# A change to a kernel

A Trainium2 kernel in Tile. Each change is traced through the code before it is run; then its result is given, and at the end why.

## The inputs

From the reference program:

~~~python
D_MODEL = 2048
BATCH = 1
SEQ = 256
DEPTH = 2
N_A_LAYERS = DEPTH // 2
N_B_LAYERS = DEPTH - N_A_LAYERS
CONV_WIDTH = 31
N_HEADS = 16
HEAD_DIM = D_MODEL // N_HEADS
D_FF = -(-(8 * D_MODEL) // (3 * 256)) * 256
BRANCHES = ((128, 1), (512, 4), (2048, 16))
BLOCK = 128
RMS_EPS = 1e-6
LN_EPS = 1e-5
kernel_name = "yoco_conformer_dilated_alibi"
_drawn_inputs = setup_inputs
def setup_inputs(seed: int = 0) -> dict:
    key = jax.random.key(seed)
    ks = jax.random.split(key, 24)
    D, F, W = D_MODEL, D_FF, CONV_WIDTH
    def dense(k, shape, fan_in):
        return jax.random.normal(k, shape, jnp.float32) * (fan_in ** -0.5)
    def gain(k, shape):
        return 1.0 + 0.02 * jax.random.normal(k, shape, jnp.float32)
    def bias(k, shape):
        return 0.02 * jax.random.normal(k, shape, jnp.float32)
    return {
        "x": jax.random.normal(ks[0], (BATCH, SEQ, D), jnp.float32),
        "a_norm_g": gain(ks[1], (N_A_LAYERS, D)),
        "conv_w1": dense(ks[2], (N_A_LAYERS, D, 2 * D), D),
        "conv_b1": bias(ks[3], (N_A_LAYERS, 2 * D)),
        "conv_dw": dense(ks[4], (N_A_LAYERS, W, D), W),
        "conv_dw_b": bias(ks[5], (N_A_LAYERS, D)),
        "conv_ln_g": gain(ks[6], (N_A_LAYERS, D)),
        "conv_ln_b": bias(ks[7], (N_A_LAYERS, D)),
        "conv_w2": dense(ks[8], (N_A_LAYERS, D, D), D),
        "conv_b2": bias(ks[9], (N_A_LAYERS, D)),
        "kv_norm_g": gain(ks[10], (D,)),
        "w_k": dense(ks[11], (D, D), D),
        "w_v": dense(ks[12], (D, D), D),
        "b_norm_g": gain(ks[13], (N_B_LAYERS, D)),
        "w_q": dense(ks[14], (N_B_LAYERS, D, D), D),
        "w_o": dense(ks[15], (N_B_LAYERS, D, D), D),
        "ffn_norm_g": gain(ks[16], (DEPTH, D)),
        "ffn_w_gate": dense(ks[17], (DEPTH, D, F), D),
        "ffn_w_up": dense(ks[18], (DEPTH, D, F), D),
        "ffn_w_down": dense(ks[19], (DEPTH, F, D), F),
        "final_norm_g": gain(ks[20], (D,)),
    }
def setup_inputs(seed=0):
    import zlib
    import numpy as np
    out = dict(_drawn_inputs(seed))
    spreads = {}
    factors = {'a_norm_g': 3.868,
     'conv_b1': 3.753,
     'conv_ln_g': 3.528,
     'conv_ln_b': 4.124,
     'kv_norm_g': 7.289,
     'b_norm_g': 8.0,
     'ffn_norm_g': 3.105,
     'final_norm_g': 2.864}
    for name, (base, spread) in spreads.items():
        noise = np.random.default_rng([zlib.crc32(name.encode()), seed]).standard_normal(out[name].shape)
        drawn = base * np.exp(spread * noise) if base else spread * noise
        out[name] = __import__('jax').numpy.asarray(drawn.astype(out[name].dtype))
    for name, factor in factors.items():
        out[name] = (out[name] * factor).astype(out[name].dtype)
    return out
~~~

## The kernel

This version passes the check below. Parts that the changes do not touch are left out, as marked.

~~~python
from contextlib import ExitStack, contextmanager, nullcontext
import numpy as np
import concourse.bass as bass
import concourse.tile as tile
from concourse import mybir
from concourse._compat import with_exitstack
F32 = mybir.dt.float32
F32R = mybir.dt.float32r
AF = mybir.ActivationFunctionType
ALU = mybir.AluOpType
AX = mybir.AxisListType
PSUM = bass.MemoryType.PSUM
P = 128
D = 2048
S = 256
DT = D // P
F = 5632
FT = F // P
NH = 16
TAPS = 31
PAD = TAPS - 1
RMS_EPS = 1e-6
LN_EPS = 1e-5
SCALE = P ** -0.5
SLOPES = [2.0 ** (-8.0 * (h + 1) / NH) for h in range(NH)]
BRANCHES = ((128, 1), (512, 4), (2048, 16))
GK, NB = 4, 256
GKV, NBV = 2, 512
RAW, AHEAD = 3, 2
NATIVE = 4
TAPS_OF = [(6, 0)] * 14 + [(6, 6), (3, 13)]
GLU_BEHIND = {j: 5 for j in range(8, 15)} | {15: 13}
GATED = 15
SUMS = 7
SUMS_X = 2 * SUMS
ITEMS_0 = "nnnnnnSnSnSnSnSnSnSnnn", "nnSnSnSnSnSnSnSnSnSnnn"
ITEMS_1 = "nnnnnnSnSnSnSnSnSnSnnn", "nnSnSnSnSnSnSnSnSnnnnn"
SUMS_D = ITEMS_0[1].count("S")
SUMS_FF = 4
LATE = 4
ITEMS_FF = "nnS0S1S0S1"
LAST_FF = "nnSnSnSn"
ITEMS_KV = "nnnnSnSn", "nnS0S1S0S1", "nnS0S1S0S1", "nnSnSnSn"
ASIDE_KV = (), (0, 2), (1, 2), (1, 2)
SUMS_KV = 4
ITEMS_O = "nnnnSnSn", "nnSnSnSn"
SUMS_O, REST_O = 3, (0, 1)
ITEMS_2 = "nnnnnnnn", "nnSnSnSn"
SUMS_2, REST_2 = 3, (0, 1)
_VEC = {}
_NV = 0
for _n, _w in (("a_g", DT), ("b1", 2 * DT), ("dw", DT * TAPS), ("dw_b", DT), ("ln_g", DT), ("ln_b", DT),
               ("kv_g", DT), ("b_g", DT), ("f0_g", DT), ("f1_g", DT), ("eps", 2)):
    _VEC[_n] = _NV
    _NV += _w
C_ONES, C_ID, C_DIST, C_CNT = 0, P, 2 * P, 5 * P
_NC = 8 * P
def _constants():
    c = np.zeros((P, _NC), np.float32)
    c[:, C_ONES:C_ONES + P] = 1.0 / D
    c[:, C_ID:C_ID + P] = np.eye(P, dtype=np.float32)
    p = np.arange(P)[:, None]
    k = np.arange(P)[None, :]
    for i, (qo, ko) in enumerate(((0, 0), (P, 0), (P, P))):
        dist = (p + qo) - (k + ko)
        cnt = np.zeros((P, P), np.float32)
        for window, dil in BRANCHES:
            cnt += (dist >= 0) & (dist % dil == 0) & (dist <= window)
        c[:, C_DIST + i * P:C_DIST + (i + 1) * P] = np.where(cnt > 0, dist, 1e30)
        c[:, C_CNT + i * P:C_CNT + (i + 1) * P] = cnt
    return c
FIRST, LINE = 16512, 512
def _up(n, k):
    return -(-n // k) * k
def _bc(ap, n):
    return ap.unsqueeze(1).broadcast_to([ap.shape[0], n, ap.shape[1]])
@with_exitstack
def trunk(ctx: ExitStack, tc: tile.TileContext, xT, xN, b2, vec, const, w1, w2, wk, wv, wq, wo, wg0, wu0, wd0, wg1, wu1, wd1, fing, out):
    nc = tc.nc
    fp = ctx.enter_context(tc.tile_pool(name="fp", bufs=1))
    vecs = fp.tile([P, _NV], F32, name="vecs")
    small = {n: [fp.tile([P, 8], F32, name=f"{n}{i}") for i in range(k)] for n, k in (("table", 2), ("rstdn", 1), ("den", 3), ("m", 2), ("ss", 2))}
    turn = dict.fromkeys(small, 0)
    used_b = _up(4 * _NV, 32) + 32 * sum(map(len, small.values()))
    fp.tile([P, (_up(FIRST + used_b, LINE) - FIRST - used_b) // 4], F32, name="fill")
    def little(name, n):
        i = turn[name]
        turn[name] = (i + 1) % len(small[name])
        return small[name][i][:, 0:n]
    cp = ctx.enter_context(tc.tile_pool(name="cp", bufs=1))
    rp = ctx.enter_context(tc.tile_pool(name="rp", bufs=1))
    wp = ctx.enter_context(tc.tile_pool(name="wp", bufs=1))
    sp = ctx.enter_context(tc.tile_pool(name="sp", bufs=2))
    cst = cp.tile([P, _NC], F32, name="cst")
# ... lines 95 to 100 left out
    def v(name, i, n=1):
        o = _VEC[name] + i
        return vecs[:, o:o + n]
    hT = rp.tile([P, DT, S], F32, name="hT")
    class Joined:
        def __init__(self):
            self.parts = []
        def add(self, tile, n):
            first = sum(k for _, k in self.parts)
            self.parts.append((tile, n))
            return first
        def __getitem__(self, key):
            k = key[1]
            at = k.start if isinstance(k, slice) else k
            for tile, n in self.parts:
                if at < n:
                    break
                at -= n
            return tile[(key[0], slice(at, at + k.stop - k.start) if isinstance(k, slice) else at, *key[2:])]
    def new_x(pool, name, n=DT):
        return pool.tile([P, n, 2, S], F32R, name=name)
    def joined_x():
        x = Joined()
        x.add(new_x(rp, "x", SUMS_X), SUMS_X)
        x.add(new_x(rp, "xrest", DT - SUMS_X), DT - SUMS_X)
        return x
# ... lines 127 to 129 left out
    def plan(w, u, kt_n, gk=GK):
        blocks.extend((w, u, g, gk) for g in range(kt_n // gk))
    def ff_items(c):
        return "n" * (D // NBV * 2) if not c else LAST_FF if c == F // NBV - 1 else ITEMS_FF
    def pairs_of(items, n_sums):
        n = n_sums if "S" in items else 0
        return iter(range(n)), iter(range(items.count("S"), len(items.replace("1", ""))))
    def plan_two(a, b, items, n_sums, n_rest, outer=(), slots=(0,), home=None):
        sums, plain = pairs_of(items, n_sums)
# ... lines 139 to 143 left out
        for item in items[2:len(items) - n_rest]:
# ... lines 145 to 152 left out
            else:
                k = next(plain)
                blocks.extend((*w, k, GKV) for w in ab)
        rest = list(plain)
        assert len(rest) == n_rest and next(sums, None) is None
        blocks.extend((*w, k, GKV) for w in ab for k in rest)
    TURNS = ((0, 0), (1, 0), (0, 1), (1, 1), (0, 2), (0, 3), (1, 2), (1, 3))
    blocks.extend((w1, u, g, GK) for u, g in TURNS)
    for u in range(2, DT):
        plan(w1, u, DT)
    for pair, items in enumerate(ITEMS_2):
        plan_two((w2, 2 * pair), (w2, 2 * pair + 1), items, items.count("S"), REST_2[pair])
    for wg, wu, wd in ((wg0, wu0, wd0), (wg1, wu1, wd1)):
        for c in range(F // NBV):
            plan_two((wg, c), (wu, c), ff_items(c), ff_items(c).count("S"), 0, (1, 2) if c > 1 else (), (0, 1) if c < F // NBV - 1 else (0,))
        for half, items in enumerate(ITEMS_1 if wd is wd1 else ITEMS_0):
            plan_two((wd, 2 * half), (wd, 2 * half + 1), items, items.count("S"), 3)
        if wd is wd0:
            for pair, items in enumerate(ITEMS_KV):
                w, c = (wv, wk)[pair // 2], pair % 2 * 2
# ... lines 173 to 185 left out
    def in_order(eng):
        with tc.issue_after(last_split[eng]) if eng in last_split else nullcontext():
            made = []
            yield made
        last_split[eng] = made[-1].ins
    def load_sums(n, w, slot):
        m = next((m for m in range(n, len(all_sums)) if all_sums[m][3] == slot), None)
        if m is None or all_sums[m][4] is not w:
            return
        a, b, k = all_sums[m][0:3]
        src = [w[c, k].rearrange("p (k n) -> p k n", k=GKV) for w, c in (a, b)]
        four = places[2 + slot]
        nc.gpsimd.dma_start(four[:, 0:4:3, :], src[0])
        nc.gpsimd.dma_start(four[:, 1:3, :], src[1])
    def load_first_sums(w, four, t13, t24, *more):
        places[:] = t13, t24, four, *more
        load_sums(next(n for n, s in enumerate(all_sums) if s[0][0] is w), w, 0)
    waiting = []
    anchor = []
    def beside():
        def low(hi, lo, raw):
            with in_order("POOL") as made:
                made.append(nc.gpsimd.tensor_tensor(out=lo, in0=raw, in1=hi.bitcast(F32), op=ALU.subtract))
            tc.add_manual_dep(made[-1].ins, (anchor.pop() if anchor else last_split["DVE"]).name,
                              mybir.DependencyInfo(mybir.DependencyClass.Sync, mybir.DependencyReason.DATA), reason="beside")
        while waiting:
            low(*waiting.pop())
    def split(hi, lo, raw, here=True):
        with in_order("ACT") as made:
            made.append(nc.scalar.copy(hi, raw))
        if not here:
            waiting.append((hi, lo, raw))
            if anchor:
                beside()
            return
        with in_order("DVE") as made:
            made.append(nc.vector.tensor_tensor(out=lo, in0=raw, in1=hi.bitcast(F32), op=ALU.subtract))
    def emit_sums(n, q, _):
        hi, lo = (wp.tile([P, GKV, NBV], F32R, name=n, bufs=AHEAD + 2) for n in ("whi", "wlo"))
# ... lines 225 to 227 left out
        def less(o, a, b):
            with in_order("DVE") as made:
                made.append(nc.vector.tensor_tensor(out=o, in0=a, in1=b, op=ALU.subtract))
# ... lines 231 to 243 left out
    def emit_block():
# ... lines 245 to 248 left out
        w, u, g, gk = blocks[i]
        natural = any(w is a for a in (wg0, wu0, wd0, wg1, wu1, wd1, wv, wk, wo))
        shape = [P, gk, GK * NB // gk]
        native = NATIVE if g == 0 and w is w1 else 0
# ... lines 253 to 255 left out
        if native:
            raw = conv_pool[0].tile(shape, F32, name="rawn", bufs=2)
        else:
            raw = wp.tile(shape, F32, name="raw", bufs=RAW)
        hi = lo = None
        if native < gk:
            hi = wp.tile(shape, F32R, name="whi", bufs=AHEAD + 2)
            lo = wp.tile(shape, F32R, name="wlo", bufs=AHEAD + 2)
# ... lines 264 to 284 left out
    def next_block(w, u, g, ahead=AHEAD):
        i = used[0]
        used[0] += 1
        assert blocks[i][0] is w and blocks[i][1:3] == (u, g)
        while len(ready) < min(len(blocks), i + 1 + ahead):
            emit_block()
        return ready[i]
    queue = []
    def later(n, fn):
        queue.append([n, fn])
    def tick():
        for e in queue:
            e[0] -= 1
        for e in [e for e in queue if e[0] < 0]:
            queue.remove(e)
            e[1]()
    def flush():
        while queue:
            tick()
    one = ctx.enter_context(tc.tile_pool(name="one", bufs=1, space=PSUM))
# ... lines 305 to 310 left out
        def wide():
            for k, hi, _, m in tiles:
                nc.tensor.matmul(bk[:, m, :, :], hi, x[:, k, :, :], start=k == 0, stop=k == kt_n - 1 and turned, skip_group_check=True)
        def narrow():
            for k, _, lo, m in tiles:
                nc.tensor.matmul(bk[:, m, 0, :], lo, x[:, k, 0, :], start=False, stop=k == kt_n - 1 and not turned, skip_group_check=True)
# ... lines 317 to 319 left out
    def bank2():
        return psum[-1].tile([P, 2, 2, S], F32, name="pp", bufs=2)
    def aux(shape):
        return psum[-1].tile(shape, F32, name="aux", bufs=3 if len(psum) > 1 else 5)
    def project(w, u, kt_n, x):
        bk = bank2()
        n = kt_n // GK
        for g in range(0, n, 2):
            parts = [next_block(w, u, q)[1:] for q in range(g, min(g + 2, n))]
            group(bk, x, parts, g * GK, kt_n)
            for _ in parts:
                tick()
        return bk
    def project_mixed(w, units, x, xf):
        bks = [aux([P, 2, S]) if i else psum[-1].tile([P, 2, S], F32, name="pp", bufs=2) for i in range(len(units))]
# ... lines 335 to 355 left out
    def nat(jobs, stop=False):
        for o, xs, hi, _, start in jobs:
            nc.tensor.matmul(o, xs[0], hi, start=start, stop=False, skip_group_check=True)
        for o, xs, hi, _, start in jobs:
            nc.tensor.matmul(o, xs[1], hi, start=False, stop=False, skip_group_check=True)
        last = {id(o): n for n, (o, *_) in enumerate(jobs)}
        for n, (o, xs, _, lo, _) in enumerate(jobs):
            nc.tensor.matmul(o, xs[0], lo, start=False, stop=stop and last[id(o)] == n, skip_group_check=True)
    def tokens(x, kt, t):
        return [x[:, kt, i, t * P:(t + 1) * P] for i in range(2)]
    def collect(bk, pool, name, bufs):
        t = pool.tile([P, 2, S], F32, name=name, bufs=bufs)
        nc.scalar.copy(t, bk[:, :, 1, :])
        nc.vector.tensor_tensor(out=t, in0=bk[:, :, 0, :], in1=t, op=ALU.add)
        return t
    def split_scaled(x, i, g, h=None):
        h = hT[:, i, :] if h is None else h
        nc.scalar.activation(x[:, i, 0, :], h, AF.Identity, scale=g)
        nc.vector.scalar_tensor_tensor(out=x[:, i, 1, :], in0=h, scalar=g, in1=x[:, i, 0, :].bitcast(F32),
                                       op0=ALU.mult, op1=ALU.subtract)
    def table(func, ins):
        with tc.issue_after(ins):
            nc.scalar.activation(little("table", 1), ones[:, 0:1], func)
    class Norm:
        def __init__(self):
            self.acc = sp.tile([P, 2, S], F32, name="sqacc", bufs=1)
            self.n = 0
        def add(self, pair, square=nc.scalar, add=nc.gpsimd):
            sq = sp.tile([P, 2, S], F32, name="sq") if self.n else self.acc
            if square is nc.scalar:
                nc.scalar.activation(sq, pair, AF.Square)
            else:
                square.tensor_tensor(out=sq, in0=pair, in1=pair, op=ALU.mult)
            if self.n:
                add.tensor_tensor(out=self.acc, in0=self.acc, in1=sq, op=ALU.add)
            self.n += 1
        def rstd(self):
            st = aux([P, S])
            for i in range(2):
                nc.tensor.matmul(st, ones, self.acc[:, i, :], start=i == 0, stop=i == 1)
            r = sp.tile([P, S], F32, name="rstd")
            nc.scalar.activation(r, st, AF.Sqrt, bias=rms_eps)
            nc.vector.reciprocal(r, r)
            self.r = r
        def rstd_nat(self, bank=None):
            st = aux([P, 2]) if bank is None else bank()[:, 0, 0, 0:2]
            for t in range(2):
                for i in range(2):
                    nc.tensor.matmul(st[:, t:t + 1], self.acc[:, i, t * P:(t + 1) * P], ones[:, 0:1], start=i == 0, stop=i == 1)
            r = little("rstdn", 2)
            nc.scalar.activation(r, st, AF.Sqrt, bias=rms_eps)
            nc.vector.reciprocal(r, r)
            self.rn = r
    def first_banks():
        b = [aux([P, NBV]) for _ in range(3)]
        return [b[0], b[2]], [b[1], one.tile([P, NBV], F32, name="b", tag="one")]
    def second_banks():
        b = [[a[:, i, :, :].rearrange("p a b -> p (a b)") for i in range(2)] for a in (bank2(), bank2())]
        return [[b[i][t] for i in range(2)] for t in range(2)]
    def wide(a):
        return a.rearrange("p (a b) -> p a b", b=P)
    def sum_up(sums, u, two, h, d, order=None):
        order = order or (lambda eng: nullcontext([]))
        h, d = h.rearrange("p (a b) -> p a b", b=S), wide(d)
        two = two.bitcast(F32)
        def op(out, a, b, op):
            with order("DVE") as made:
                made.append(nc.vector.tensor_tensor(out=out, in0=a, in1=b, op=op))
        op(h, two[:, :, 0, :], two[:, :, 1, :], ALU.add)
        a11, a21, a12, a22 = (h[:, j, t * P:(t + 1) * P] for j in range(2) for t in range(2))
        op(d[:, 0, :], a21, a22, ALU.add)
        op(d[:, 1, :], d[:, 0, :], a11, ALU.subtract)
        op(d[:, 2, :], a11, a21, ALU.subtract)
        op(d[:, 3, :], a12, d[:, 1, :], ALU.subtract)
        at = 0
        for tile, n in sums[u].parts if isinstance(sums[u], Joined) else [(sums[u], 4)]:
            hi, lo = (tile[:, :, i, :] for i in range(2))
            with order("ACT") as made:
                made.append(nc.scalar.copy(hi, d[:, at:at + n, :]))
            op(lo, d[:, at:at + n, :], hi.bitcast(F32), ALU.subtract)
            at += n
# ... lines 437 to 442 left out
        def plain(i, k, stop, ts=(0, 1), parts=None, bank=None, first=False):
            hi, lo = parts or next_block(*ab[i], k)[1:]
            nat([(cs[t][i] if bank is None else bank, tokens(act, k * GKV + j, t), hi[:, j, :], lo[:, j, :], (first or not begun[i]) and j == 0)
                 for j in range(GKV) for t in ts], stop)
            begun[i] = True
# ... lines 448 to 483 left out
    def places_of(tile, n):
        return [tile[:, k] for k in range(n)]
    def down_sums(hid):
        sums = places_of(rp.tile([P, SUMS, 4, 2, P], F32R, name="sums", tag="x"), SUMS)
        quarters = hid.parts[0][0]
        sums.append(quarters[:, 0:8:2, :, P:S])
        apart = Joined()
        apart.add(quarters[:, 8:14:2, :, P:S], 3)
        apart.add(sp.tile([P, 1, 2, P], F32R, name="apart", tag="sqacc", bufs=1), 1)
        sums.append(apart)
        return sums
    def behind(late):
        if not late:
            return None
        at = dict(last_split)
        @contextmanager
        def order(eng):
            with tc.issue_after(at[eng]):
                yield []
        return order
    def combine_into(q, ps, order=None):
        p1, p5, p6, p7 = ps
        order = order or (lambda eng: nullcontext([]))
        with order("ACT") as made:
            made.append(nc.scalar.copy(q[0][0], p1))
        for o, p, i in ((q[0][1], p6, q[0][0]), (q[1][0], p7, q[0][1]), (q[1][1], p5, q[1][0]), (q[0][1], p5, q[0][1])):
            with order("DVE") as made:
                made.append(nc.vector.tensor_tensor(out=o, in0=p, in1=i, op=ALU.add))
    def residual_of(c, t):
        return hT[:, 4 * c:4 * c + 4, t * P:(t + 1) * P]
    def turn_over(c, t, b):
        for a in range(4):
            nc.tensor.transpose(wide(b)[:, a, :], hT[:, 4 * c + a, t * P:(t + 1) * P], ident)
        nc.scalar.copy(residual_of(c, t), wide(b))
    def plus(o, p):
        return nc.vector.tensor_tensor(out=o, in0=p, in1=o, op=ALU.add).ins
    def combine(half, ps):
        r = [[residual_of(2 * half + i, t) for i in range(2)] for t in range(2)]
        p1, p5, p6, p7 = (wide(p) for p in ps)
        u2, u3 = (wide(room("sq")) for _ in range(2))
        nc.scalar.copy(u2, p1)
        plus(r[0][0], p1)
        plus(u2, p6)
        nc.vector.tensor_tensor(out=u3, in0=p7, in1=u2, op=ALU.add)
        plus(r[0][1], p5)
        plus(r[1][1], p5)
        for o, a in ((r[0][1], u2), (r[1][0], u3), (r[1][1], u3)):
            plus(o, a)
    def room(name):
        return sp.tile([P, 2, S], F32, name=name).rearrange("p a b -> p (a b)")
    def piece(scratch, c):
        return hT[:, 4 * c:4 * c + 4, :].rearrange("p a b -> p (a b)"), scratch[:, c * 4 * S:(c + 1) * 4 * S]
    silu = []
    def sets(n):
        return (first_banks, second_banks)[::1 if n % 2 == 0 else -1]
    def turn_tiles(c, j, b):
        b = b.rearrange("p (a b) -> p a b", b=S)
        for a in range(2):
            for t in range(2):
                nc.tensor.transpose(b[:, a, t * P:(t + 1) * P], residual_of(c, t)[:, 2 * j + a, :], ident)
        return b
    def copied(c, banks):
        for j, b in enumerate(banks):
            nc.scalar.copy(hT[:, 4 * c + 2 * j:4 * c + 2 * j + 2, :], b.rearrange("p (a b) -> p a b", b=S))
    def turned_over(c, banks):
        for j, b in enumerate(banks):
            turn_tiles(c, j, b)
        copied(c, banks)
    def x_of(nx, c, banks, g):
        for j, b in enumerate([turn_tiles(c, j, b) for j, b in enumerate(banks)]):
            for a in range(2):
                split_scaled(nx, 4 * c + 2 * j + a, g(4 * c + 2 * j + a), b[:, a, :])
    class Tokens:
        def __init__(self):
            self.ss = [little("ss", 8) for _ in range(2)]
        def add(self, c, t):
            junk = wide(room("sq"))
            nc.scalar.activation(junk, residual_of(c, t), AF.Square, accum_out=self.ss[t][:, c:c + 1])
        def rstd_nat(self, _=None):
            r = little("rstdn", 2)
            for t in range(2):
                nc.vector.tensor_reduce(out=r[:, t:t + 1], in_=self.ss[t][:, 0:D // NBV], axis=AX.X, op=ALU.add)
            nc.scalar.activation(r, r, AF.Sqrt, scale=1.0 / D, bias=rms_eps)
            nc.vector.reciprocal(r, r)
            self.rn = r
        def rstd(self):
            st = aux([P, S])
            for t in range(2):
                a = sp.tile([P, 2, S], F32, name="sq")[:, 0, 0:P]
                nc.vector.tensor_scalar(out=a, in0=ones, scalar1=self.rn[:, t:t + 1], scalar2=float(D), op0=ALU.mult, op1=ALU.mult)
                nc.tensor.matmul(st[:, t * P:(t + 1) * P], a, ident, start=True, stop=True)
            self.r = sp.tile([P, S], F32, name="rstd")
            nc.scalar.copy(self.r, st)
    def out_tokens(w, items, rests, act, sums, g, first):
        nx = joined_x()
        norm = Tokens()
        for pair in range(2):
            cs_set, ps_set = sets(first + pair)
            cs = cs_set()
            rest, plain = two_blocks((w, 2 * pair), (w, 2 * pair + 1), items[pair], items[pair].count("S"), rests[pair], act, sums, cs,
                                     ps_set, lambda ps: combine(pair, ps))
            for i in range(2):
                for u in rest:
                    plain(i, u, u == rest[-1])
                    tick()
                c = 2 * pair + i
# ... lines 590 to 594 left out
    def ffn_hidden(ff, scratch, wg, wu, x, norm, by_tokens, first):
        nonlocal hT
        hid = Joined()
        hid.add(new_x(ff, "hid", FT - 2 * LATE), FT - 2 * LATE)
        early = ff.tile([P, 4, NBV], F32, name="early", tag="early")
        rooms = ff.tile([P, 2, 2, NBV], F32, name="rooms", tag="late")
        sums = places_of(ff.tile([P, SUMS_FF - 1, 4, 2, P], F32R, name="xsums", tag="t8"), SUMS_FF - 1)
        apart = Joined()
        apart.add(x.parts[0][0][:, 0:2 * SUMS_FF - 2:2, :, P:S], SUMS_FF - 1)
        apart.add(sp.tile([P, 1, 2, P], F32R, name="apart", tag="sqacc", bufs=1), 1)
        sums.append(apart)
        later(2, lambda: norm.rstd_nat(bank2))
        for k in range(SUMS_FF):
            later(3 + 3 * k + k // 3, lambda k=k: sum_up(sums, k, x[:, 2 * k:2 * k + 2, :, :], room("sq"), room("sq")))
        for n in range(2 * D // NBV):
            if not by_tokens:
# ... lines 611 to 614 left out
        def keep():
            work = rp.tile([P, 8, NBV], F32, name="work", tag="hT")
            q.extend([work[:, 4 + 2 * t + i, :] for i in range(2)] for t in range(2))
            here.append(work[:, 0:4, :])
# ... lines 619 to 633 left out
            def product():
                for t in range(2):
                    (g, u), r = q[t], norm.rn[:, t:t + 1]
                    with in_order("DVE") as made:
                        made.append(nc.vector.scalar_tensor_tensor(out=u, in0=u if summed else cs[t][1], scalar=r, in1=cs[t][0] if summed else g, op0=ALU.mult, op1=ALU.mult))
            product()
        def combined(c, ps):
            if c < F // NBV - 1:
                anchor[:] = [last_split["DVE"]]
            combine_into(q, ps, in_order)
        def turned(c, cs):
            if c >= F // NBV - 2:
                hid.add(ff.tile([P, LATE, 2, S], F32R, name="hidlate", tag="early" if c < F // NBV - 1 else "late"), LATE)
            for i in range(2):
                b = cs[1][i].rearrange("p (a b) -> p a b", b=S)
                for a in range(2):
                    for t in range(2):
                        nc.tensor.transpose(b[:, a, t * P:(t + 1) * P], wide(q[t][1])[:, 2 * i + a, :], ident)
                o = hid[:, 4 * c + 2 * i:4 * c + 2 * i + 2, :, :]
                nc.scalar.copy(o[:, :, 0, :], b)
                nc.vector.tensor_tensor(out=o[:, :, 1, :], in0=b, in1=o[:, :, 0, :].bitcast(F32), op=ALU.subtract)
        for c in range(F // NBV):
# ... lines 656 to 660 left out
            if c == 0:
                load_first_sums(wg, here[0], rooms[:, 0, :, :], rooms[:, 1, :, :], early)
                load_sums(next(n for n, s in enumerate(all_sums) if s[0][0] is wg), wg, 1)
            hidden(c, cs, "S" in items)
            later(2, lambda c=c, cs=cs: turned(c, cs))
        return hid
    def residual_back(n, scratch, eng=None):
        def room_again():
            nonlocal hT
            hT = rp.tile([P, DT, S], F32, name="hT", tag="hT")
        later(n, room_again)
        for c in range(D // NBV):
            later(n + 3 * c, lambda c=c: (eng or nc.gpsimd).dma_start(*piece(scratch, c)))
    x = joined_x()
    norm = Norm()
    with tc.tile_pool(name="cv", bufs=1) as cv, tc.tile_pool(name="cvu", bufs=1) as cvu:
        conv_psum = ExitStack()
        psum.append(conv_psum.enter_context(tc.tile_pool(name="psc", bufs=1, space=PSUM)))
        conv_pool.append(cv)
        cT = cv.tile([P, DT, S], F32, name="cT")
        xf = cv.tile([P, NATIVE, S], F32, name="xf")
        diag = cv.tile([P, sum(n for _, n in TAPS_OF), P], F32, name="diag", tag="z")
        up = cvu.tile([P, DT, PAD + S], F32, name="up")
# ... lines 684 to 686 left out
        zeros = cv.tile([P, S], F32, name="gate", bufs=2)
# ... lines 688 to 691 left out
        def load_x(kt, n):
            nc.sync.dma_start(hT[:, kt:kt + n, :], xT[:, kt:kt + n, :])
            for j in range(kt, kt + n):
                if j < NATIVE:
                    nc.vector.tensor_scalar(out=xf[:, j, :], in0=hT[:, j, :], scalar1=v("a_g", j), scalar2=None, op0=ALU.mult)
                else:
                    split_scaled(x, j, v("a_g", j))
        def x_loaded():
            nc.sync.dma_start(cst, const)
            nc.sync.dma_start(vecs[:, 3 * DT:], vec[:, 3 * DT:])
            for j in range(0, DT, 2):
                norm.add(hT[:, j:j + 2, :], *((nc.gpsimd, nc.gpsimd) if j < 4 else (nc.scalar, nc.vector)))
        shift = None
        tap_made = [[] for _ in range(DT)]
        def glu(bk, halves, j):
            def times_r(part, r, k):
                with tc.issue_after(tap_made[j - 1][k]) if j in GLU_BEHIND else nullcontext():
                    nc.vector.tensor_tensor(out=part, in0=part, in1=r, op=ALU.mult)
# ... lines 710 to 714 left out
            gate = cv.tile([P, S], F32, name="gate", bufs=2)
# ... lines 716 to 722 left out
        def set_diag(i):
            j, k = on_diag[i]
            nc.scalar.activation(diag[:, i, :], ident, AF.Copy, scale=v("dw", j * TAPS + k))
        def conv(j):
# ... lines 727 to 729 left out
            if j == DT - 1:
                acc.append(psum[-1].tile([P, 2, S], F32, name="pp", bufs=2)[:, 0, :])
# ... lines 732 to 735 left out
            def tap(k):
                return up[:, j, k:k + S], v("dw", j * TAPS + k)
            def on_pe(lo, hi):
                for k in range(lo, hi):
                    nc.tensor.matmul(pe_acc, diag[:, on_diag.index((j, k)), :], tap(k)[0], start=k == 0, stop=k == n_pe - 1)
            def on_vector(k, i):
                win, w = tap(k)
                if i < 2 and not (i and begun) and (j < DT - 1 or i or not 1):
                    made = nc.scalar.activation(acc[i], win, AF.Copy, scale=w)
                    if j == DT - 1:
                        last_first[:] = [made.ins]
                elif i == 0:
                    tap_made[j].append(nc.vector.tensor_scalar(out=acc[0], in0=win, scalar1=w, scalar2=None, op0=ALU.mult).ins)
                else:
                    tap_made[j].append(nc.vector.scalar_tensor_tensor(out=acc[i % 2], in0=win, scalar=w, in1=acc[i % 2], op0=ALU.mult, op1=ALU.add).ins)
            def products(lo, hi):
                for k in range(lo, hi):
                    if k % 4 == 0:
                        parts.append(cv.tile([P, 4, S], F32, name="prod", bufs=3))
# ... lines 755 to 797 left out
        def set_shift():
            nonlocal shift
            st = aux([P, S])
            nc.tensor.matmul(st, ones, cT[:, 0, :], start=True, stop=True)
            shift = cv.tile([P, S], F32, name="shift")
            nc.scalar.activation(shift, st, AF.Copy, scale=float(DT))
        last_product = []
        last_first = []
        st = one.tile([P, 2, S], F32, name="st", tag="one")
        sqa = []
        tok = []
        def stats(j):
            if j in (0, DT - 2, DT - 1):
                sq = cv.tile([P, S], F32, name=f"sq{j}", bufs=1)
                nc.scalar.activation(sq, cT[:, j, :], AF.Square)
                sqa.append(sq)
            else:
                sq = cv.tile([P, S], F32, name="sq", bufs=2)
                nc.scalar.activation(sq, cT[:, j, :], AF.Square)
                nc.gpsimd.tensor_tensor(out=sqa[0], in0=sqa[0], in1=sq, op=ALU.add)
            with tc.issue_after(by_token(1, sq, stop=True)) if j == DT - 1 else nullcontext():
                made = nc.tensor.matmul(st[:, 0, :], ones, cT[:, j, :], start=j == 0, stop=j == DT - 1, skip_group_check=True)
            if j == DT - 2:
                part = cv.tile([P, S], F32, name="part", tag="sq", bufs=2)
# ... lines 822 to 825 left out
        def by_token(i, a, b=ones, start=False, stop=False):
            for t in range(2):
                made = nc.tensor.matmul(tok[i][:, t:t + 1], a[:, t * P:(t + 1) * P], b[:, 0:1], start=start and t == 0,
                                        stop=stop and t == 1, skip_group_check=True)
            return made.ins
        def kept_busy(n, ins, bank):
            for _ in range(n):
                with tc.issue_after(ins):
                    ins = nc.tensor.matmul(bank, ones, cst[:, 0:S], start=True, stop=True).ins
        for j in range(DT):
            if j == 9:
                hT = rp.tile([P, DT, S], F32, name="hT", tag="hT")
# ... lines 838 to 868 left out
        tok.extend((psum[-1].tile([P, 2, S], F32, name="pp", bufs=2)[:, 0, 0:2], aux([P, 2])))
# ... lines 870 to 878 left out
        psum.append(ctx.enter_context(tc.tile_pool(name="ps", bufs=1, space=PSUM)))
        still = bank2()[:, 0, 0, :]
        kept_busy(1, last_stat, still)
        z = cv.tile([P, DT, 2, S], F32R, name="z", tag="z")
        mu = cv.tile([P, S], F32, name="mu", tag="sq", bufs=2)
        mv, var, root = little("m", 2), little("m", 2), little("rstdn", 2)
        turned = cv.tile([P, 2, P], F32, name="turned", tag="shift")
        rt = aux([P, S])
        rs = sp.tile([P, S], F32, name="rstd")
        spare = cvu.tile([P, DT * (PAD + S)], F32, name="spare", tag="up")
        four, *pieces = (spare[:, a * NBV:b * NBV].rearrange("p (k n) -> p k n", n=NBV) for a, b in ((0, 4), (4, 6), (6, 8)))
        sums = [cv.tile([P, 4, 2, P], F32R, name="zsums", tag="prod", bufs=3) for _ in range(SUMS_2)]
        def centred(j, n, eng, m):
            c2 = cT[:, j:j + n, :]
            return eng.tensor_tensor(out=c2, in0=c2, in1=_bc(m, n), op=ALU.subtract)
        def scaled(j, n, r):
            c2 = cT[:, j:j + n, :]
            nc.vector.tensor_tensor(out=c2, in0=c2, in1=_bc(r, n), op=ALU.mult)
            for q in range(j, j + n):
                nc.scalar.activation(cT[:, q, :], cT[:, q, :], AF.Silu, bias=v("ln_b", q), scale=v("ln_g", q))
        def parted(j, n, step=2):
            for i in range(j, j + n, step):
                nc.vector.tensor_copy(z[:, i:i + step, 0, :], cT[:, i:i + step, :])
            for i in range(j, j + n, step):
                hi, lo = (z[:, i:i + step, m, :] for m in range(2))
                made = nc.vector.tensor_tensor(out=lo, in0=cT[:, i:i + step, :], in1=hi.bitcast(F32), op=ALU.subtract)
            return made
        with tc.manual_schedule(engines={mybir.EngineType.Activation, mybir.EngineType.DVE, mybir.EngineType.Pool}):
            nc.vector.tensor_copy(mv, mean)
            nc.vector.tensor_tensor(out=var, in0=mv, in1=mv, op=ALU.mult)
            nc.vector.tensor_tensor(out=var, in0=square, in1=var, op=ALU.subtract)
            nc.scalar.activation(root, var, AF.Sqrt, bias=ln_eps)
            nc.vector.reciprocal(root, root)
            for t in range(2):
                nc.vector.tensor_scalar(out=turned[:, t, :], in0=ident, scalar1=root[:, t:t + 1], scalar2=float(D), op0=ALU.mult, op1=ALU.mult)
                last_stat = nc.tensor.matmul(rt[:, t * P:(t + 1) * P], ones, turned[:, t, :], start=True, stop=True).ins
            kept_busy(3, last_stat, still)
            nc.scalar.copy(mu, st[:, 0, :])
            for j in range(2):
                centred(j, 1, nc.vector, st[:, 0, :])
                scaled(j, 1, rt)
            for j in (2, 4):
                centred(j, 2, nc.gpsimd, mu)
            parted(0, 2, 1)
            scaled(2, 2, rt)
            nc.vector.tensor_copy(rs, rt)
            begun = parted(2, 2).ins
            emit_block()
        def prepared(j):
            with tc.issue_after(begun):
                if j > 4:
                    centred(j, 2, nc.vector, mu)
                scaled(j, 2, rs)
                parted(j, 2)
        for j in range(4, DT, 2):
            later(max(0, j - 6), lambda j=j: prepared(j))
        for k in range(SUMS_2):
            later((11, 14, 17)[k], lambda k=k: sum_up(sums, k, z[:, 2 * k:2 * k + 2, :, :], room("sq"), room("sq")))
        later(12, lambda: load_first_sums(w2, four, *pieces))
        x, norm = out_tokens(w2, ITEMS_2, REST_2, z, sums, "f0_g", 0)
    kept = ctx.enter_context(tc.tile_pool(name="kept", bufs=2, space=bass.MemoryType.DRAM))
    with tc.tile_pool(name="ff", bufs=1) as ff:
        scratch = kept.tile([P, DT * S], F32, name="residual")
        hid = ffn_hidden(ff, scratch, wg0, wu0, x, norm, True, 0)
        buf = ff.tile([P, 6, NBV], F32, name="t", tag="t8")
        sums = down_sums(hid)
        rest = rp.tile([P, 2, NBV], F32, name="rest", tag="xrest")
        residual_back(8, scratch)
        kept_h = kept.tile([P, DT * S], F32, name="residual")
        later(6, lambda: load_first_sums(wd0, buf[:, 0:4, :], buf[:, 4:6, :], rest))
        for u in range(SUMS_D):
            later((1, 2, 4, 5, 7, 18, 24, 70, 82)[u], lambda u=u: sum_up(sums, u, hid[:, 2 * u:2 * u + 2, :, :], room("sq"), room("sq"), behind(u >= 5)))
        norm = Tokens()
        def turn_back(c, cs, n):
            for t in range(2):
                plus(residual_of(c, t), wide(cs[t][c % 2]))
                norm.add(c, t)
            nc.gpsimd.dma_start(*reversed(piece(kept_h, c)))
            banks = [cs[t][c % 2] for t in range(2)]
            if c < 2:
                later(n, lambda: turned_over(c, banks))
                return
            later(n, lambda: x_of(x, c, banks, lambda j: v("kv_g", j)))
            later(n + 2, lambda: copied(c, banks))
        for half, items in enumerate(ITEMS_0):
            cs = (first_banks if half else second_banks)()
            rest, plain = two_blocks((wd0, 2 * half), (wd0, 2 * half + 1), items, items.count("S"), 3, hid, sums, cs,
                                     second_banks if half else first_banks, lambda ps: combine(half, ps))
            if half:
                x = joined_x()
                for i in range(8):
                    later(i // 4, lambda i=i: split_scaled(x, i, v("kv_g", i)))
            for i in range(2):
                for u in rest:
                    plain(i, u, u == rest[-1])
                    tick()
                turn_back(2 * half + i, cs, 1 if half else 2 * i + 2)
    with tc.tile_pool(name="at", bufs=1) as ap:
        vn = ap.tile([P, 2, D], F32, name="vn")
        def head(h, q):
            e = ap.tile([P, 3 * P], F32, name="e", bufs=3)
            den = little("den", 2)
            pT = ap.tile([P, 3, P], F32, name="pT", bufs=2)
            halves = ((0, slice(0, P)), (1, slice(P, 3 * P)))
            def weights():
                sc = aux([P, 3 * P])
                nc.tensor.matmul(sc[:, 0:P], q[:, 0:P], kT[:, h, 0:P], start=True, stop=True)
                nc.tensor.matmul(sc[:, P:3 * P], q[:, P:S], kT[:, h, :], start=True, stop=True)
                nc.vector.scalar_tensor_tensor(out=e, in0=distm, scalar=-SLOPES[h] / SCALE, in1=sc, op0=ALU.mult, op1=ALU.add)
                m = little("m", 2)
                for t, sl in halves:
                    nc.vector.tensor_reduce(out=m[:, t:t + 1], in_=e[:, sl], axis=AX.X, op=ALU.max)
                nc.vector.tensor_scalar(out=m, in0=m, scalar1=-SCALE, scalar2=None, op0=ALU.mult)
                for t, sl in halves:
# ... lines 993 to 999 left out
            def transpose():
                pt = one.tile([P, 3, P], F32, name="pt", tag="one")
                for a in range(3):
                    nc.tensor.transpose(pt[:, a, :], e[:, a * P:(a + 1) * P], ident)
                nc.scalar.copy(pT, pt)
            def values():
                po = aux([P, S])
                nc.tensor.matmul(po, vn[:, 0, h * P:(h + 1) * P], pT[:, 0:2, :], start=True, stop=False)
                nc.tensor.matmul(po[:, P:S], vn[:, 1, h * P:(h + 1) * P], pT[:, 2, :], start=False, stop=True)
                nc.scalar.copy(o[:, h, 0, :], po)
                nc.vector.tensor_tensor(out=o[:, h, 1, :], in0=po, in1=o[:, h, 0, :].bitcast(F32), op=ALU.subtract)
            for n, fn in zip((1, 3, 4) if h < NH - 2 else (0, 1, 2), (weights, transpose, values)):
                later(n, fn)
        rooms = ap.tile([P, 16, NBV], F32, name="rooms", tag="o")
        sums = places_of(ap.tile([P, SUMS_KV - 1, 4, 2, P], F32R, name="xsums", tag="osums"), SUMS_KV - 1)
        sums += places_of(ap.tile([P, 1, 4, 2, P], F32R, name="xsum", tag="piece0"), 1)
        q = [[rooms[:, 8 + 2 * t + i, :] for i in range(2)] for t in range(2)]
        kT = ap.tile([P, DT, S], F32, name="kT")
        def load_both():
            load_first_sums(wv, rooms[:, 0:4, :], rooms[:, 4:6, :], rooms[:, 6:8, :], rooms[:, 12:16, :])
            load_sums(next(n for n, s in enumerate(all_sums) if s[4] is wv), wv, 1)
        later(1, load_both)
        for k in range(SUMS_KV):
            later((1, 3, 14, 21)[k], lambda k=k: sum_up(sums, k, x[:, 2 * k:2 * k + 2, :, :], room("sq"), room("sq"), behind(k >= 2)))
        later(3, norm.rstd_nat)
        def combined(pair, ps):
            if pair < len(ITEMS_KV) - 1:
                anchor[:] = [last_split["DVE"]]
            combine_into(q, ps, in_order)
        def keys_turned(pair, cs):
            for i in range(2):
                for n in range(2):
                    b = cs[n][i].rearrange("p (a b) -> p a b", b=S)
                    for a in range(2):
                        for t in range(2):
                            nc.tensor.transpose(b[:, a, t * P:(t + 1) * P], wide(q[t][i])[:, 2 * n + a, :], ident)
                    u = 4 * (2 * (pair - 2) + i) + 2 * n
                    nc.scalar.copy(kT[:, u:u + 2, :], b)
# ... lines 1038 to 1042 left out
                for k, n in enumerate((11, 17, 21, 7, 7, 12, 18, 22)):
                    later(n, lambda k=k: [split_scaled(x, j, v("b_g", j)) for j in (2 * k, 2 * k + 1)])
            two_blocks((w, c), (w, c + 1), items, items.count("S"), 0, x, sums, cs, ps_set, lambda ps: combined(pair, ps))
            if pair < len(ITEMS_KV) - 1:
                emit_block()
                beside()
            for i in range(2):
                for t in range(2):
                    with in_order("DVE") as made:
                        made.append(nc.vector.tensor_tensor(out=q[t][i], in0=cs[t][i], in1=q[t][i], op=ALU.add))
                    to = q[t][i] if w is wk else vn[:, t, (c + i) * NBV:(c + i + 1) * NBV]
                    nc.scalar.activation(to, q[t][i], AF.Identity, scale=norm.rn[:, t:t + 1])
            if w is wk:
                later(2, lambda pair=pair, cs=cs: keys_turned(pair, cs))
        def outputs():
            nonlocal o
            o = new_x(ap, "o")
        o = None
        later(3, norm.rstd)
        later(4, outputs)
        osums = places_of(ap.tile([P, SUMS_O, 4, 2, P], F32R, name="osums"), SUMS_O)
        pieces = [ap.tile([P, 2, NBV], F32, name=f"piece{i}") for i in range(2)]
        residual_back(8, kept_h, nc.sync)
        for u in range(DT // 2):
            qT = collect(project(wq, u, DT, x), ap, "t", 3)
            nc.vector.tensor_tensor(out=qT, in0=qT, in1=_bc(norm.r, 2), op=ALU.mult)
            for i in range(2):
                head(2 * u + i, qT[:, i, :])
            if 3 <= u < 3 + SUMS_O:
                later(4, lambda k=u - 3: sum_up(osums, k, o[:, 2 * k:2 * k + 2, :, :], room("sq"), room("sq")))
        later(4, lambda: load_first_sums(wo, ap.tile([P, 4, NBV], F32, name="four", tag="kT"), *pieces))
        x, norm = out_tokens(wo, ITEMS_O, REST_O, o, osums, "f1_g", 1)
    with tc.tile_pool(name="ff", bufs=1) as ff:
        scratch = kept.tile([P, DT * S], F32, name="residual")
        hid = ffn_hidden(ff, scratch, wg1, wu1, x, norm, True, 1)
        ss = [little("ss", 8) for t in range(2)]
        buf = ff.tile([P, 6, NBV], F32, name="t", tag="t8")
        gain = [cst[:, i * NBV:(i + 1) * NBV] for i in range(2)]
        sums = down_sums(hid)
        rest = rp.tile([P, 2, NBV], F32, name="rest", tag="xrest")
        residual_back(8, scratch)
        later(6, lambda: table(AF.Sqrt, silu[-1]))
        later(6, lambda: load_first_sums(wd1, buf[:, 0:4, :], buf[:, 4:6, :], rest))
        for u in range(SUMS_D):
            later((1, 2, 4, 5, 7, 18, 24, 70, 82)[u], lambda u=u: sum_up(sums, u, hid[:, 2 * u:2 * u + 2, :, :], room("sq"), room("sq"), behind(u >= 5)))
        def load_gain(half):
            for i in range(2):
                c = 2 * half + i
                nc.gpsimd.dma_start(gain[i], fing[:, c * NBV:(c + 1) * NBV])
        later(3 * SUMS + 2, lambda: load_gain(0))
        def add(c, t, p):
            h = residual_of(c, t)
            plus(h, wide(p))
            junk = sp.tile([P, 2, S], F32, name="sq").rearrange("p a b -> p (a b)")
            nc.vector.scalar_tensor_tensor(out=wide(junk), in0=h, scalar=1.0, in1=h, op0=ALU.mult, op1=ALU.mult,
                                           accum_out=ss[t][:, c:c + 1])
            if c < D // NBV - 2:
                nc.gpsimd.tensor_tensor(out=h, in0=h, in1=wide(gain[c % 2]), op=ALU.mult)
        squared = []
        def done(t, p):
            c = D // NBV - 1
            r, so_far = ss[t][:, 5:6], ss[t][:, 4:5]
            if isinstance(p, list):
                for k, b in enumerate(p):
                    h = residual_of(c, t)[:, 2 * k:2 * k + 2, :]
                    plus(h, wide(b))
                    junk = wide(room("sq")[:, 0:S])
                    if k:
                        squared.append(nc.vector.scalar_tensor_tensor(out=junk, in0=h, scalar=1.0, in1=h, op0=ALU.mult, op1=ALU.mult,
                                                                      accum_out=ss[t][:, c:c + 1]).ins)
                    else:
                        nc.scalar.activation(junk, h, AF.Square, accum_out=ss[t][:, 6:7])
                        nc.scalar.activation(ss[t][:, 7:8], ss[t][:, 6:7], AF.Identity, scale=1.0 / D, bias=so_far)
                so_far = ss[t][:, 7:8]
            else:
                add(c, t, p)
            nc.scalar.activation(r, ss[t][:, c:c + 1], AF.Sqrt, scale=1.0 / D, bias=so_far)
            nc.vector.reciprocal(r, r)
            o = [wp.tile([P, GKV, NBV], F32, name="raw", bufs=RAW)]
            o.append(ff.tile([P, GKV, NBV], F32, name="last", tag="t8") if t else wp.tile([P, GKV, NBV], F32, name="raw", bufs=RAW))
            def put(i, eng):
                h, y = residual_of(i, t), o[i // 2][:, i % 2, :]
                if eng is nc.vector:
                    nc.vector.scalar_tensor_tensor(out=wide(y), in0=h, scalar=r, in1=wide(gain[i % 2]), op0=ALU.mult, op1=ALU.mult)
                else:
                    nc.scalar.activation(wide(y), h, AF.Identity, scale=r)
                (nc.scalar if i < 2 else nc.sync).dma_start(out[t, :, i * NBV:(i + 1) * NBV], y)
            return put
        for half, items in enumerate(ITEMS_1):
            cs_set, ps_set = sets(half)
            cs = cs_set()
            if half:
                load_gain(half)
            rest, plain = two_blocks((wd1, 2 * half), (wd1, 2 * half + 1), items, items.count("S"), 3, hid, sums, cs,
                                     ps_set, lambda ps: combine(half, ps))
            for i in range(2):
                c = 2 * half + i
                if c < D // NBV - 1:
                    for u in rest:
                        plain(i, u, u == rest[-1])
                        tick()
                    for t in range(2):
# ... lines 1145 to 1152 left out
                end, *halves = aux([P, NBV]), aux([P, S]), aux([P, S])
                for n, u in enumerate(rest):
                    held.append(next_block(wd1, c, u)[1:])
                    plain(i, u, u == rest[-1], (0,), held[n], end, n == 0)
                put = done(0, end)
                for k in (0, 1):
                    put(k, nc.scalar)
                put(2, nc.vector)
                for n, u in enumerate(rest[:-1]):
                    plain(i, u, u == rest[-2], (1,), held[n])
                plus(residual_of(c, 1), wide(cs[1][i]))
                for k, b in enumerate(halves):
                    nat([(b, tokens(hid, rest[-1] * GKV + j, 1), *(a[:, j, k * S:(k + 1) * S] for a in held[-1]), j == 0) for j in range(GKV)], True)
                put, of_first = done(1, halves), put
                with tc.issue_after(squared[-1]):
# ... lines 1168 to 1170 left out
def _rows(a):
    return np.ascontiguousarray(a.reshape(-1, P).T)
def _blocks(w, gk=GK, nb=NB):
    k, n = w.shape
    b = w.reshape(k // (gk * P), gk, P, n // nb, nb).transpose(3, 0, 2, 1, 4)
    return np.ascontiguousarray(b).reshape(n // nb, k // (gk * P), P, gk * nb)
def _layout(x, a_norm_g, conv_w1, conv_b1, conv_dw, conv_dw_b, conv_ln_g, conv_ln_b, conv_w2, conv_b2, kv_norm_g,
# ... lines 1178 to 1183 left out
    return {
# ... lines 1185 to 1190 left out
        "wo": _blocks(w_o[0], GKV, NBV),
        "wg0": _blocks(ffn_w_gate[0], GKV, NBV), "wu0": _blocks(ffn_w_up[0], GKV, NBV), "wd0": _blocks(ffn_w_down[0], GKV, NBV),
        "wg1": _blocks(ffn_w_gate[1], GKV, NBV), "wu1": _blocks(ffn_w_up[1], GKV, NBV), "wd1": _blocks(ffn_w_down[1], GKV, NBV),
        "fing": np.ascontiguousarray(np.broadcast_to(final_norm_g, (P, D))),
    }
def kernel(**inputs):
    import concourse.bacc as bacc
    from concourse.bass_utils import run_bass_kernel_spmd
    arrays = _layout(**{n: np.asarray(a) for n, a in inputs.items()})
    nc = bacc.Bacc("TRN2", target_bir_lowering=False, num_devices=1)
    args = [nc.dram_tensor(n, a.shape, mybir.dt.from_np(a.dtype), kind="ExternalInput").ap() for n, a in arrays.items()]
    o = nc.dram_tensor("out", (2, P, D), F32, kind="ExternalOutput").ap()
    with tile.TileContext(nc) as tc:
        trunk(tc, *args, o)
    r = run_bass_kernel_spmd(nc, [arrays], core_ids=[0])
    got = r.results[0]["out"]
    return np.ascontiguousarray(got).reshape(1, S, D)
~~~

## The check

Each version is built for the chip and then run in the instruction-level simulator with its race detector on. The run must end, and the outputs must be finite and agree with the reference within bounds. A version can fail by a data race, a semaphore race, a deadlock, NaN or inf, wrong values, a read of memory that it has not written, or a refusal by the build. The simulator fills memory that was never written with NaN and refuses most reads of bytes that still belong to an earlier tile. Tile gives a tile its slot at its first write; tiles of one tag take their slots in the order in which the code first writes them, while other ready work may be reordered; a deadlock over slots is found when the kernel is built. The race detector takes semaphore waits and drains, with what follows from them, as order. Queue order serves between TensorE's matmuls and transposes, except in the row-tile case below; on another engine it does not order a compute instruction's write after an earlier compute instruction's read, whatever the distance. It also counts as data races, when nothing orders them, two engines on one PSUM bank and 32-partition quadrant, reads included; two matmuls from different row tiles of one tiling mode into one bank and quadrant; and two Pool instructions in which different Q7 cores both read or both write the same 16 partitions, the cores being counted from each operand's start partition. A wait on an engine's compute instruction covers its earlier compute instructions. Most reads of SBUF or PSUM bytes last written under another tensor's name are refused, padding included.

## Change 1, to the kernel above

~~~diff
--- before.py
+++ after.py
@@ -33,8 +33,8 @@
 GATED = 15
 SUMS = 7
 SUMS_X = 2 * SUMS
-ITEMS_0 = "nnnnnnSnSnSnSnSnSnSnnn", "nnSnSnSnSnSnSnSnSnSnnn"
-ITEMS_1 = "nnnnnnSnSnSnSnSnSnSnnn", "nnSnSnSnSnSnSnSnSnnnnn"
+ITEMS_0 = "nnnnSnSnSnSnSnSnSnSnnn", "nnSnSnSnSnSnSnSnSnSnnn"
+ITEMS_1 = "nnnnSnSnSnSnSnSnSnSnnn", "nnSnSnSnSnSnSnSnSnSnnn"
 SUMS_D = ITEMS_0[1].count("S")
 SUMS_FF = 4
 LATE = 4
@@ -945,9 +945,9 @@
         rest = rp.tile([P, 2, NBV], F32, name="rest", tag="xrest")
         residual_back(8, scratch)
         kept_h = kept.tile([P, DT * S], F32, name="residual")
-        later(6, lambda: load_first_sums(wd0, buf[:, 0:4, :], buf[:, 4:6, :], rest))
+        later(3, lambda: load_first_sums(wd0, buf[:, 0:4, :], buf[:, 4:6, :], rest))
         for u in range(SUMS_D):
-            later((1, 2, 4, 5, 7, 18, 24, 70, 82)[u], lambda u=u: sum_up(sums, u, hid[:, 2 * u:2 * u + 2, :, :], room("sq"), room("sq"), behind(u >= 5)))
+            later((1, 2, 4, 5, 7, 18, 24, 34, 82)[u], lambda u=u: sum_up(sums, u, hid[:, 2 * u:2 * u + 2, :, :], room("sq"), room("sq"), behind(u >= 5)))
         norm = Tokens()
         def turn_back(c, cs, n):
             for t in range(2):
@@ -1082,9 +1082,9 @@
         rest = rp.tile([P, 2, NBV], F32, name="rest", tag="xrest")
         residual_back(8, scratch)
         later(6, lambda: table(AF.Sqrt, silu[-1]))
-        later(6, lambda: load_first_sums(wd1, buf[:, 0:4, :], buf[:, 4:6, :], rest))
+        later(3, lambda: load_first_sums(wd1, buf[:, 0:4, :], buf[:, 4:6, :], rest))
         for u in range(SUMS_D):
-            later((1, 2, 4, 5, 7, 18, 24, 70, 82)[u], lambda u=u: sum_up(sums, u, hid[:, 2 * u:2 * u + 2, :, :], room("sq"), room("sq"), behind(u >= 5)))
+            later((1, 2, 4, 5, 7, 18, 24, 34, 82)[u], lambda u=u: sum_up(sums, u, hid[:, 2 * u:2 * u + 2, :, :], room("sq"), room("sq"), behind(u >= 5)))
         def load_gain(half):
             for i in range(2):
                 c = 2 * half + i
~~~

### Trace

1. Hunks in order.
 - `ITEMS_0[0]`, `ITEMS_1[0]`: first "S" moves from index 6 to index 4, so 8 S rather than 7. `ITEMS_1[1]`: 9 S rather than 8. Touches the block plan, `sums[7]` and `sums[8]`, and the weight order of `wd0` and `wd1`.
 - First down projection: `load_first_sums(wd0, ...)` moves from `later(6` to `later(3`. Touches `buf` (tag "t8") and `rest` (tag "xrest").
 - `sum_up` of u=7 moves from 70 to 34. Touches hid columns 0,2,4,6 (tokens P:S), which are `sums[7]`.
 - The same two edits for `wd1`.

2. Shapes. `ITEMS_0[0]` new: 4 + 16 + 2 = 22 characters, 8 S and 14 n. `pairs_of` gives plain `range(8, 22)`, 14 entries, and sums `range(8)`. FT/GKV = 44/2 = 22. `items[2:19]` ends with the S at index 18, leaving `rest` = 19, 20, 21, so `len(rest) == n_rest` holds with 3. `ITEMS_1[1]` now equals `ITEMS_0[1]`: 9 S, plain 9..21, same rest. `SUMS_D` stays 9, so all nine `sums` exist. The asserts hold.

3. Does any plain block read hid bytes that `sums[7]` or `sums[8]` overwrite? `sums[7]` is `quarters[:, 0:8:2, :, P:S]`, hid 0,2,4,6, blocks 0..3. `sums[8]` takes hid 8,10,12, blocks 4..6. In half 0 plain starts at 8 (hid 16), in half 1 at 9. Blocks 0..6 are read only by `sum_up` u=0..6, queued at 1,2,4,5,7,18,24, all before 34 and 82. Tile sees the write after those reads in program order. No overlap.

4. Is `sums[7]` written before the S with u=7 in half 0? If not, that product takes hid's own finite values. `later(n)` fires on tick n+1, hence tick 35. The bodies of `two_blocks` and `step` are left out, so the ticks per item are not printed. Let a plain pair cost a ticks and an S cost s. New S7 sits at index 18, behind 11 n and 7 S: 11a + 7s ticks. The passing version needs u=8 (tick 83) before its S8 in `wd0` half 1: 12a + 7s + 6 (rest, printed `tick()`) + 10a + 8s = 22a + 15s + 6 ≥ 83. Times 7/15 this gives about 10.3a + 7s ≥ 35.9, so 11a + 7s exceeds 35. Under that uniform count the write comes first.

5. Other sums, with a = 2 from two blocks per pair, hence s ≥ 3. S0 follows 8 ticks and u=0 fires on 2. S4 follows 16+12 = 28 (needs 8), S5 18+15 = 33 (needs 19), S6 20+18 = 38 (needs 25). For S8 in half 1: 22+8s+6+20+8s = 48+16s, at least 96 against 83, in both down projections. `wd1` now reads `sums[8]`, including its `apart` tile, which the unchanged `sum_up` at 82 writes.

6. Are `places` replaced before S0's weights are split? `emit_block` and `emit_sums` are partly left out. Four n are 8 blocks; `next_block` runs AHEAD = 2 further, so the ninth is emitted at i = 6, after about 6 ticks. `later(3)` fires on tick 4. `ITEMS_O[0]` has the same "nnnnS" opening, with its load at `later(4`, tick 5, queued just before its two-block call. The new load is one tick earlier than that tested arrangement.

7. Does the earlier DMA overwrite live bytes? `buf` takes the "t8" slot of `xsums`, and `rest` that of x's "xrest"; their readers are the gate and up products, all emitted before `ffn_hidden` returns. Only `turned` of the last chunk is still queued (tick 3); it reads `q` and banks, and writes `hidlate` in "late". It touches neither slot. The DMA waits on earlier work only, so no slot cycle arises. `load_sums` refuses a different weight through `all_sums[m][4] is not w`, so the old places have no later user.

8. Ordering edges: `behind(u >= 5)` reads `last_split` when the entry fires, so u=7's edges go to already traced instructions. No backward edge. `room("sq")` rotates two slots, with `sum_up` finishing its reads within one call.

9. The last S of `ITEMS_1[1]` now sits directly before the rest. `ITEMS_0[1]` and the old `ITEMS_1[0]` have that spacing: `combine` must land before the residual is squared, after three rest ticks. The banks are the same `sets(1)`; `end, *halves` take three aux slots after c=2's rest. Lines 1145 to 1152 are left out, but nothing printed puts a new reader there. `load_gain` remains at tick 24 and at half 1, while `ident` is last used in `turned` at tick 3.

10. Weighing. No printed line yields a fault. The riskiest new access is the half 0 product reading `sums[7]`; `later(... 34 ...)` against 11a + 7s ticks closes it, supported by the passing bound at 82. Next is the S0 weight load, covered by the `ITEMS_O` opening. Left-out tick counts leave some doubt, which would show as wrong values or as a read of memory that it has not written. The forecast is a pass.

Verdict before the run: it passes the check (chance of passing: 83 in 100).

### Result

The version passed the check. It also gave the right result on a Trainium2 chip.

## Why change 1 passed

A near version read memory that it had not written, or went out of bounds:

~~~text
RuntimeError: Attempt to read data for sbuf tensor t_7243 (id: 1016) accessed memory that's potentially conflicting with
  - xsums_3441 (line 601, id: 398)
~~~

From that version to this one:

~~~diff
--- before.py
+++ after.py
@@ -946,5 +946,5 @@
         residual_back(8, scratch)
         kept_h = kept.tile([P, DT * S], F32, name="residual")
-        later(6, lambda: load_first_sums(wd0, buf[:, 0:4, :], buf[:, 4:6, :], rest))
+        later(3, lambda: load_first_sums(wd0, buf[:, 0:4, :], buf[:, 4:6, :], rest))
         for u in range(SUMS_D):
             later((1, 2, 4, 5, 7, 18, 24, 34, 82)[u], lambda u=u: sum_up(sums, u, hid[:, 2 * u:2 * u + 2, :, :], room("sq"), room("sq"), behind(u >= 5)))
@@ -1083,5 +1083,5 @@
         residual_back(8, scratch)
         later(6, lambda: table(AF.Sqrt, silu[-1]))
-        later(6, lambda: load_first_sums(wd1, buf[:, 0:4, :], buf[:, 4:6, :], rest))
+        later(3, lambda: load_first_sums(wd1, buf[:, 0:4, :], buf[:, 4:6, :], rest))
         for u in range(SUMS_D):
             later((1, 2, 4, 5, 7, 18, 24, 34, 82)[u], lambda u=u: sum_up(sums, u, hid[:, 2 * u:2 * u + 2, :, :], room("sq"), room("sq"), behind(u >= 5)))
~~~

The deciding rule comes from the code: `load_first_sums` must run before the first block of S0 is emitted, because it sets `places` and issues the DMA that gives `buf` its first write.

Moving the first S from index 6 to 4 puts 8 plain blocks ahead of it instead of 12. With `AHEAD` = 2, `next_block` emits the ninth block at its seventh call. At one tick per block, that is after 6 ticks. An entry made with `later(6` fires on tick 7, too late; `later(3` fires on tick 4. In the kernel before the change, the thirteenth block came at the eleventh call, after 10 ticks, so `later(6` was in time there.

The near version keeps `later(6`, and its message says a read of `t_7243` met bytes of `xsums_3441`. Both `buf` (named "t") and `xsums` carry tag "t8", so the read came before `t` had been written there.

Likely, since `emit_sums` is partly left out, the first piece of S0 used the old `places` and a later piece read `buf[:, 4:6, :]` after the switch, with nothing written there. The two `later(3` lines are the whole difference between the two versions. The `wd1` line by itself: not run.

The trace in hindsight. The forecast was right. Step 6 decided it: the ninth block emitted at i = 6 after about 6 ticks, against a load on tick 4. The same count puts `later(6` on tick 7, too late, which is what the near version's run shows; the trace did not draw that comparison. One sentence of step 3 is too wide: `sum_up` forms only four sums per u, so the other products of an S must take quarters of blocks 0..6 from hid itself. The even columns' tokens P:S, which `sums[7]` and `sums[8]` overwrite, are the quarter that enters only through those sums, so its conclusion stands. Steps 4 and 5 rested on the uniform tick costs a and s, with `two_blocks` left out; step 6 rested on left-out parts of `emit_block` and `emit_sums`, and step 9 on left-out lines around the rest. The pass settles the doubt in step 4: `sums[7]` at `34` was written soon enough for half 0. It also settles the three aux banks of step 9 for this build.

To carry over. When a change makes a prefetched block come earlier in a plan, recount in ticks, less the look-ahead, whether the deferred call that first writes its staging buffer still fires before that block is emitted.
